# A change to a kernel

A Trainium2 kernel in raw Bass. Each change is traced through the code before it is run; then its result is given, and at the end why.

## The inputs

From the reference program:

~~~python
D_MODEL = 1024
BATCH = 1
SEQ = 512
DEPTH = 1
N_BRANCH = 3
MIX_W = D_MODEL // 2
RWKV_HEAD = 64
RWKV_HEADS = MIX_W // RWKV_HEAD
RWKV_DECAY_RANK = 64
RWKV_A_RANK = 64
RWKV_G_RANK = 128
RWKV_GN_EPS = RWKV_HEAD * 1e-5
S5_GROUP = 16
S5_GROUPS = MIX_W // S5_GROUP
S5_STATE = 64
GLA_HEADS = 4
GLA_DV = MIX_W // GLA_HEADS
GLA_DK = GLA_DV // 2
GLA_GATE_RANK = 16
GLA_GATE_NORM = 16.0
GLA_CHUNK = 64
N_MEM = 256
XA_HEADS = 4
XA_HEAD = D_MODEL // XA_HEADS
D_FF = 2816
CONV_W = 3
NORM_EPS = 1e-6
RWKV_SIZES = (MIX_W, MIX_W, MIX_W, RWKV_DECAY_RANK, RWKV_A_RANK, RWKV_G_RANK)
RWKV_COLS = 3 * MIX_W + RWKV_DECAY_RANK + RWKV_A_RANK + RWKV_G_RANK
S5_COLS = MIX_W
GLA_SIZES = (GLA_HEADS * GLA_DK, GLA_HEADS * GLA_DK, MIX_W, GLA_GATE_RANK, MIX_W)
GLA_COLS = 2 * GLA_HEADS * GLA_DK + 2 * MIX_W + GLA_GATE_RANK
GATE_COLS = N_BRANCH * D_MODEL
IN_SIZES = (RWKV_COLS, S5_COLS, GLA_COLS, GATE_COLS)
N_IN = RWKV_COLS + S5_COLS + GLA_COLS + GATE_COLS
DEPTH_2 = 2
def setup_inputs(seed=0):
    out = dict(first_inputs(seed))
    for name, value in second_inputs(seed + 1).items():
        if name != "x":
            out[name + "_2"] = value
    return out
def setup_inputs(seed=0):
    import zlib
    import numpy as np
    out = dict(_drawn_inputs(seed))
    spreads = {}
    factors = {'rw_w_up': 3.807,
     'rw_a0': 4.933,
     'rw_k_k': 8.0,
     'rw_k_a': 8.0,
     'rw_ln_w': 8.0,
     'rw_ln_b': 8.0,
     's5_a_re': 64.0,
     's5_a_im': 40.856,
     's5_b_re': 58.808,
     's5_b_im': 57.624,
     's5_c_re': 58.96,
     's5_c_im': 57.256,
     's5_log_step': 42.312,
     's5_b_glu': 8.0,
     'gla_norm': 8.0,
     'norm_mem': 8.0,
     'norm_xattn': 8.0,
     'norm_ffn': 3.951,
     'ffn_conv_b': 3.916,
     'ctx_2': 4.053,
     'norm_mix_w_2': 3.673,
     'attn_q_norm_2': 8.0,
     'attn_k_norm_2': 8.0,
     'hgrn_out_norm_2': 6.91,
     'norm_ffn_w_2': 3.218}
    for name, (base, spread) in spreads.items():
        noise = np.random.default_rng([zlib.crc32(name.encode()), seed]).standard_normal(out[name].shape)
        drawn = base * np.exp(spread * noise) if base else spread * noise
        out[name] = __import__('jax').numpy.asarray(drawn.astype(out[name].dtype))
    for name, factor in factors.items():
        out[name] = (out[name] * factor).astype(out[name].dtype)
    return out
~~~

## The kernel

This version passes the check below. Parts that the changes do not touch are left out, as marked.

~~~python
import math
from contextlib import ExitStack, contextmanager
import numpy as np
import concourse.bass as bass
from concourse import mybir
from concourse.alu_op_type import AluOpType as ALU
F32 = mybir.dt.float32
F32R = mybir.dt.float32r
ACT = mybir.ActivationFunctionType
AX = mybir.AxisListType
P = 128
D = 1024
DT = D // P
L = 512
CTX = 256
T = CTX + L
HALF = T // 2
MEM = 256
LAT, CTX_ = slice(CTX, T), slice(0, CTX)
# ... lines 20 to 59 left out
        self.sem, self.base = sem, 0
    def at(self, k, i=None, per=0):
        return self.base + k if i is None else i * per + (self.base + k)
# ... lines 63 to 66 left out
        self.eng, self.sem, self.n, self.i, self.per = eng, count.sem, count.base, None, 0
    def tick(self):
        self.n += 1
        return 1
    def now(self):
        return self.n if self.i is None else self.i * self.per + self.n
# ... lines 73 to 84 left out
        self.counts, self.made = {}, {}
# ... lines 86 to 93 left out
        self.tiles = 0
    def sb(self, name, shape, ctx=None, dtype=F32):
        self.made[name] = self.made.get(name, 0) + 1
        if self.made[name] > 1:
            name += f"_{self.made[name]}"
        return (ctx or self.ctx).enter_context(self.nc.sbuf_tensor(name, shape, dtype))
    def count(self, name):
        if name not in self.counts:
            self.counts[name] = Count(self.ctx.enter_context(self.nc.semaphore(name)))
        return self.counts[name]
    def vec(self, name, t=0, w=1):
        return self.V[:, VCOL[name] + t:VCOL[name] + t + w]
    def const(self, name, a=0, w=None):
        w = dict(CONSTS)[name] if w is None else w
        return self.K[:, CCOL[name] + a:CCOL[name] + a + w]
    @contextmanager
    def stage(self):
        ends = {}
        with self.nc.Block() as block:
            yield block, ends
        for name, k in ends.items():
            self.count(name).base += k
    def engine(self, eng, name, ends):
        return Steps(eng, self.count(name))
# ... lines 118 to 126 left out
    k.V = k.sb("vectors", [P, NV])
    k.K = k.sb("constants", [P, NC_])
    k.X = k.sb("residual", [P, DT, T])
    k.ring = k.sb("ring", [P, 2, SLOT])
    k.MOD = k.sb("modulation", [P, ADA_TILES, 2])
    k.BANKS = k.ctx.enter_context(nc.psum_tensor("banks", [P, 8, 512], F32))
    k.PS = [k.BANKS[:, b, :] for b in range(8)]
# ... lines 134 to 138 left out
        c.base = 8
    k.dve_steps = k.count("vector_steps")
    k.act_steps = k.count("scalar_steps")
# ... lines 142 to 156 left out
        def _(sp):
            sp.dma_start(k.out, k.X[:, :, LAT]).then_inc(stored.sem, 16)
            sp.wait_ge(stored.sem, 16)
# ... lines 160 to 162 left out
        self.hi = k.sb(name + "_high", [P, tiles, width], ctx, F32R)
        self.lo = k.sb(name + "_low", [P, tiles, width], ctx, F32R)
    def at(self, t, cols, rows=slice(0, P)):
        c = slice(cols.start - self.first, cols.stop - self.first)
        return self.hi[rows, t, c], self.lo[rows, t, c]
# ... lines 168 to 183 left out
        before = sum(1 for x in lay.owner[:n % lay.per_slot + 1] if x == name) + (n // lay.per_slot) * len(mine)
        return lay.k.emptied[name].sem, self.value(lay.k.emptied[name].base, len(mine), before)
class Layer:
    def __init__(self, k, section, nslots, tiles, nparts, on, split=False):
        self.k, self.tiles, self.nparts, self.split = k, tiles, nparts, split
# ... lines 189 to 242 left out
    cols = wide // kt
    rounded, ready = k.count("weights_rounded"), k.count("weights_split")
# ... lines 245 to 266 left out
        def made(count, place, n=1):
            s, i, j = place
            return count.at(s * tiles + j + n) if i is None else count.at(s * tiles + j + n, i, lay.body * tiles)
        def low(e, place):
            s, i, j = place
            b = (s * tiles + j) % 2
            e.eng.wait_ge(rounded.sem, made(rounded, place))
            low_part(e, by_k(WL, b), weights((lay.g0 + s) % 2, j), by_k(WH, b))
            e.eng.wait_ge(e.sem, e.now())
            e.eng.sem_inc(ready.sem, 1)
        with k.stage() as (block, ends):
            @block.sync
            def _(sp):
                lay.load_ahead(sp, keep_free)
# ... lines 281 to 336 left out
def norm(k, src, n, cols, gain, dst, scale=None, shift=None, ones="ones", scalefree=False):
    squared, summed, rooted = (k.count(x) for x in ("squared", "squares_summed", "rooted"))
    a, b = cols
    w = b - a
    made, rounded = k.count("norm_made"), k.count("norm_rounded")
# ... lines 342 to 369 left out
            def _(pe):
                for t in range(n):
                    pe.wait_ge(squared.sem, squared.at(t + 1))
                    pe.matmul(k.PS[4][:, 0:w], k.const("ones"), sq[:, t % 2, 0:w],
                              start=(t == 0), stop=(t == n - 1)).then_inc(summed.sem, 1)
# ... lines 375 to 406 left out
    e.eng.activation(out, mean, ACT.Ln, scale=scale, bias=eps[0:out.shape[0], :]).then_inc(e.sem, e.tick())
    e.eng.wait_ge(e.sem, e.now())
    e.eng.activation(out, out, ACT.Exp, scale=-0.5).then_inc(e.sem, e.tick())
# ... lines 410 to 412 left out
    X = k.X
    k.H = H = Split(k, "normed", L, s, first=CTX)
# ... lines 415 to 426 left out
        def _(v):
            v.sem_inc(k.emptied["vector"].sem, 8)
            v.sem_inc(k.emptied["scalar"].sem, 8)
            for x, eps in k.eps.items():
                v.memset(eps[:], x)
# ... lines 432 to 462 left out
        def _(v):
            e = k.engine(v, "vector_steps", ends)
            for t in range(n):
                v.tensor_copy(k.X[:, t, CTX:T], src[:, t, :]).then_inc(e.sem, e.tick())
                v.wait_ge(e.sem, e.now())
            ends["vector_steps"] = n
# ... lines 469 to 474 left out
def at(buf, t, a=None, b=None):
    a = 0 if a is None else a
    b = buf.shape[2] if b is None else b
    if isinstance(t, int):
        return buf[:, t, a:b]
    return buf[:, bass.ds(t, 1), a:b].rearrange("p a n -> p (a n)")
# ... lines 481 to 515 left out
                def _(v):
                    e = k.engine(v, "vector_steps", ends)
                    v.tensor_scalar(OM[:], k.vec("mu", 0, 16), -1.0, 1.0, ALU.mult, ALU.add).then_inc(e.sem, e.tick())
                    v.wait_ge(e.sem, e.now())
                    ends["vector_steps"] = 1
# ... lines 521 to 537 left out
    squashed, made, taken = k.count("squashed"), k.count("products_ready"), k.count("operands_ready")
# ... lines 539 to 545 left out
            def _(sp):
                sp.dma_start(WS[:], k.dram["rw_up"]).then_inc(fetched.sem, 16)
                for n in range(2):
                    ada_load(k, sp, n)
            @block.gpsimd
            def _(g):
                e = k.engine(g, "gpsimd_steps", ends)
                g.memset(CW[:], 0.0).then_inc(e.sem, e.tick())
                g.wait_ge(e.sem, e.now())
                g.sem_inc(cleared.sem, 1)
                ends["gpsimd_steps"] = 1
# ... lines 557 to 636 left out
        EL, EX, EN, BI, V = (buf(x) for x in ("el", "ex", "en", "bi", "v"))
# ... lines 638 to 659 left out
            def _(sp):
                for n in range(2, ADA_GROUPS):
                    sp.wait_ge(ada_used.sem, ada_used.at(n))
                    ada_load(k, sp, n)
                sp.wait_ge(ada_used.sem, ada_used.at(ADA_GROUPS + 1))
                k.load_slot(sp, k.place["gates0"] + 1)
            @block.gpsimd
            def _(g):
                e = k.engine(g, "gpsimd_steps", ends)
                with e.loop(L // C, 1) as i:
                    g.wait_ge(ada_used.sem, ada_used.at(1, i, PER_A))
                    g.tensor_copy(CWC[:], CW[:, :, bass.ds(i * (2 * PER_A), ADA_ROWS + 2 * PER_A)]).then_inc(e.sem, e.tick())
                    g.wait_ge(e.sem, e.now())
                    g.sem_inc(windowed.sem, 1)
                ends["gpsimd_steps"] = e.n - k.pool_steps.base
# ... lines 675 to 844 left out
    operands, products, rooted = k.count("operands_ready"), k.count("products_ready"), k.count("rooted")
# ... lines 846 to 891 left out
            def _(a):
                e = k.engine(a, "scalar_steps", ends)
                for t in range(MT):
                    a.wait_ge(products.sem, products.at(SUMS.index((2, t)) + 1))
                    inverse_root(e, B[:, t % 2, 1, :], k.PS[4 * (t % 2) + 2][:], 1.0 / 64, k.eps[GN_EPS])
                    a.sem_inc(rooted.sem, 1)
                ends["scalar_steps"] = 2 * MT
# ... lines 899 to 902 left out
        def keep(e, t, part, ps, at_):
            e.eng.activation(at(U, t), ps[:], ACT.Copy).then_inc(e.sem, e.tick())
            e.eng.wait_ge(e.sem, e.now())
# ... lines 906 to 915 left out
            def _(v):
                e = k.engine(v, "vector_steps", ends)
                v.tensor_tensor(Y[:], Y[:], S[:], ALU.mult).then_inc(e.sem, e.tick())
                v.wait_ge(e.sem, e.now())
                ends["vector_steps"] = 1
# ... lines 921 to 940 left out
        def _(sp):
            sp.dma_start(SB[:], k.dram["s5b"]).then_inc(fetched.sem, 16)
            sp.dma_start(SC[:], k.dram["s5c"]).then_inc(fetched.sem, 16)
            sp.dma_start(IOTA[:], k.dram["iota"]).then_inc(fetched.sem, 16)
# ... lines 945 to 1007 left out
        ends.update(small_weights_loaded=48, squashed=2, operands_ready=1)
    angles, tables, driven = k.count("angles_ready"), k.count("tables_ready"), k.count("drive_used")
    forced, turned, summed = k.count("products_ready"), k.count("operands_ready"), k.count("exps_ready")
# ... lines 1011 to 1027 left out
            def turn(i):
                x, tau = ANG[:, i % 2], W["tau"][:, i:i + 1]
                a.activation(x[:, 0, :], IOTA[:], ACT.Copy, scale=tau).then_inc(e.sem, e.tick())
                a.activation(x[:, 1, :], IOTA[:], ACT.Identity, scale=tau, bias=k.eps[0.25][:]).then_inc(e.sem, e.tick())
                a.wait_ge(e.sem, e.now())
                a.sem_inc(turns.sem, 1)
# ... lines 1034 to 1111 left out
        ends.update(turns_ready=ST, angles_ready=ST, tables_ready=ST, drive_used=ST, products_ready=ST, operands_ready=ST,
                    exps_ready=ST, exps_used=MT)
# ... lines 1114 to 1118 left out
        def keep(e, t, part, ps, at_):
            e.eng.activation(at(PG, t), ps[:], ACT.Copy).then_inc(e.sem, e.tick())
            e.eng.wait_ge(e.sem, e.now())
# ... lines 1122 to 1126 left out
    fetched, made, out, back = (k.count(x) for x in ("small_weights_loaded", "products_ready", "squashed", "operands_ready"))
# ... lines 1128 to 1132 left out
            def _(sp):
                sp.dma_start(WG[:], k.dram["gk_up"]).then_inc(fetched.sem, 16)
            @block.tensor
            def _(pe):
                pe.wait_ge(fetched.sem, fetched.at(16))
                for t in range(2):
                    mm = pe.matmul(k.PS[t][:], WG[0:16, t * P:t * P + P], GKD[0:16, :])
                mm.then_inc(made.sem, 1)
# ... lines 1141 to 1177 left out
        V, EE = k.sb("glc_v", [P, 2, 4, C], s), k.sb("glc_end", [P, 2, 2, 1], s)
# ... lines 1179 to 1287 left out
    squared, summed, rooted = (k.count(x) for x in ("squared", "squares_summed", "rooted"))
# ... lines 1289 to 1305 left out
            def _(pe):
                pe.wait_ge(squared.sem, squared.at(1))
                for h in range(4):
                    pe.matmul(k.PS[h][:], k.const("ones"), SQ[:, h, :]).then_inc(summed.sem, 1)
            @block.vector
            def _(v):
                e = k.engine(v, "vector_steps", ends)
                v.wait_ge(rooted.sem, rooted.at(1))
                v.scalar_tensor_tensor(OT[:], OT[:], k.vec("gla_norm"), SQ[:], ALU.mult, ALU.mult).then_inc(e.sem, e.tick())
                v.wait_ge(e.sem, e.now())
                v.tensor_tensor(Y[:], OT[:], PG[:, 8:12, :], ALU.mult).then_inc(e.sem, e.tick())
                v.wait_ge(e.sem, e.now())
                ends["vector_steps"] = 2
            ends.update(squared=1, squares_summed=4, rooted=1)
def cross_attention(k):
    X = k.X
    loaded = k.count("inputs_loaded")
    with ExitStack() as s0:
        H = Split(k, "normed", L, s0, first=CTX)
        with ExitStack() as s:
            MN = k.sb("memory", [P, DT, MEM], s)
            KT = k.sb("xa_keys", [P, DT, MEM], s)
            VT = k.sb("xa_values", [P, MEM // P, D], s)
# ... lines 1329 to 1331 left out
                def _(sp):
                    sp.dma_start(MN[:], k.dram["mem"]).then_inc(loaded.sem, 16)
                    sp.wait_ge(loaded.sem, loaded.at(16))
# ... lines 1335 to 1358 left out
class Rows:
    def __init__(self, parts, partition_start=0):
        (self.hi, self.lo), self.partition_start = parts, partition_start
class Job:
    def __init__(self, q, k, keys, queries, v, out):
        self.q, self.k, self.keys, self.queries, self.v, self.out = q, k, keys, queries, v, out
def attention(k, jobs, scale):
    units = [(j, qt) for j, job in enumerate(jobs) for qt in range(job.queries // P)]
    last_of = {}
    for u, (j, qt) in enumerate(units):
        last_of[j] = u
    n_units = len(units)
# ... lines 1371 to 1376 left out
    scored, maxed, exped, normed, turned, kept_s, kept_v, made, taken = (k.count(x) for x in (
        "scores_ready", "maximum_ready", "exps_ready", "probs_ready", "probs_turned", "turned_kept_scalar",
        "turned_kept_vector", "products_ready", "products_taken"))
    with ExitStack() as s:
        PB = k.sb("at_probs", [P, 2, kmax], s)
        PT = k.sb("at_turned", [P, 2, kmax // P, qmax], s)
        OS = k.sb("at_out", [P, 2, qmax], s)
        parted = k.count("output_parted")
        MX, NM, SM, RS = (k.sb("at_" + x, [P, 2], s) for x in ("max", "bias", "sum", "inverse"))
        with k.stage() as (block, ends):
# ... lines 1387 to 1438 left out
            def _(v):
# ... lines 1440 to 1465 left out
                def normalise(u):
                    x = slice(u % 2, u % 2 + 1)
                    probs = PB[:, u % 2, 0:jobs[units[u][0]].keys]
# ... lines 1469 to 1472 left out
                def keep(u):
                    j, qt = units[u]
# ... lines 1475 to 1478 left out
                    v.tensor_copy(PT[:, j % 2, 1:2 * n:2, qt * P:qt * P + P],
                                  k.PS[5][:, 0:n * P].rearrange("p (c n) -> p c n", n=P)).then_inc(kept_v.sem, 1)
# ... lines 1481 to 1492 left out
            def _(g):
                e = k.engine(g, "gpsimd_steps", ends)
                for n, (j, o) in enumerate(outs):
# ... lines 1496 to 1499 left out
                    g.tensor_copy(r.hi, x).then_inc(e.sem, e.tick())
# ... lines 1501 to 1503 left out
                    g.sem_inc(parted.sem, 1)
                ends["gpsimd_steps"] = e.n - k.pool_steps.base
            @block.scalar
            def _(a):
                e = k.engine(a, "scalar_steps", ends)
                def exponentials(u):
                    job = jobs[units[u][0]]
                    b, x = 2 * (u % 2), slice(u % 2, u % 2 + 1)
                    a.wait_ge(maxed.sem, maxed.at(u + 1))
                    if u >= 2:
                        a.wait_ge(turned.sem, turned.at(u - 1))
                    sc = k.BANKS[:].rearrange("p b n -> p (b n)")[:, b * 512:b * 512 + job.keys]
                    a.activation(PB[:, u % 2, 0:job.keys], sc, ACT.Exp, scale=scale, bias=NM[:, x],
                                 accum_out=SM[:, x]).then_inc(e.sem, e.tick())
                    a.wait_ge(e.sem, e.now())
                    a.sem_inc(exped.sem, 1)
                def keep(u):
                    j, qt = units[u]
                    a.wait_ge(turned.sem, turned.at(u + 1))
                    if qt == 0 and j >= 2:
                        a.wait_ge(made.sem, made.at(first_out[j - 1]))
                    n = jobs[j].keys // P // 2
                    a.activation(PT[:, j % 2, 0:2 * n:2, qt * P:qt * P + P],
                                 k.PS[4][:, 0:n * P].rearrange("p (c n) -> p c n", n=P),
                                 ACT.Copy).then_inc(kept_s.sem, 1)
# ... lines 1529 to 1535 left out
            ends.update(output_parted=len(outs), scores_ready=n_units, maximum_ready=n_units, exps_ready=n_units, probs_ready=n_units,
                        probs_turned=n_units, turned_kept_scalar=n_units, turned_kept_vector=n_units,
                        products_ready=len(outs), products_taken=len(outs))
def conv_ffn(k):
    X = k.X
    squashed = k.count("squashed")
    with ExitStack() as s:
        U = Split(k, "ffn_hidden", L, s, first=CTX, tiles=FT)
        with ExitStack() as s1:
            H = Split(k, "normed", L, s1, first=CTX)
# ... lines 1546 to 1575 left out
def both_parts(e, U, t, x):
    hi, lo = at(U.hi, t), at(U.lo, t)
    e.eng.tensor_copy(hi, x).then_inc(e.sem, e.tick())
# ... lines 1579 to 1581 left out
def second_block(k):
    s = k.arena2
    X = k.X
    norm(k, lambda t: X[:, t, LAT], DT, (0, L), lambda t: k.vec("norm_final", t), lambda t: X[:, t, LAT])
    MOD = k.MOD
    GN = k.sb("scaled_gains", [P, 4, DT, 2], s)
    modulation(k, MOD, GN)
    def normed(dst, layer, which, with_ctx=True):
        for c, cols in ((1, LAT), (0, CTX_)):
# ... lines 1591 to 1603 left out
    def swiglu_latent(up, down, layer):
        with ExitStack() as s1:
            U = Split(k, "ffn_hidden", L, s1, first=CTX, tiles=FT)
            with ExitStack() as s2:
                H = Split(k, "normed", L, s2, first=CTX)
# ... lines 1609 to 1625 left out
    def swiglu(H, up, down, layer, parts):
        with ExitStack() as s1:
            U = k.sb("ffn_hidden", [P, FT, T], s1)
            def act(e, t, part, ps, at_):
                a, b = (CTX, T) if part == 0 else (0, CTX)
# ... lines 1631 to 1639 left out
            linear(k, up, [H.operand(LAT), H.operand(CTX_)][:parts], act,
                   on=["scalar", "scalar", "vector", "vector"])
            gated(down, lambda c: lambda kk: U[:, kk, c], layer, 1, parts, kt=FT, tiles=1)
    with ExitStack() as s1:
        H = Split(k, "normed", T, s1)
        normed(H.at, 0, 0)
        gqa(k, H, lambda: gated("wo2", H.operand, 0, 0, 2))
        if k.upto == 20:
            return debug_copy(k, X[:, :, LAT], DT)
        normed(H.at, 0, 1)
        swiglu(H, "ffn_up2", "ffn_down2", 0, 2)
    if k.upto == 21:
        return debug_copy(k, X[:, :, LAT], DT)
    with ExitStack() as s1:
        OH = k.sb("hgrn_out", [P, DT, L], s1)
        with ExitStack() as s2:
            k.H = k.sb("normed", [P, DT, T], s2)
            normed(lambda t, cols: k.H[:, t, cols], 1, 0)
# ... lines 1658 to 1662 left out
    norm(k, lambda t: X[:, t, LAT], DT, (0, L), lambda t: k.vec("final2", t), lambda t: X[:, t, LAT])
def modulation(k, MOD, GN):
    with k.stage() as (block, ends):
        @block.sync
        def _(sp):
            sp.wait_ge(k.count("context_loaded").sem, 16)
        @block.vector
        def _(v):
            e = k.engine(v, "vector_steps", ends)
            for layer in range(2):
                for which in range(2):
                    row = 48 * layer + 24 * which + 8
                    w = k.vec("nffn2" if which else "nmix2", 8 * layer, 8)
                    v.scalar_tensor_tensor(GN[:, 2 * layer + which], MOD[:, row:row + 8, :], 1.0,
                                           w.rearrange("p (t a) -> p t a", a=1).to_broadcast([P, DT, 2]),
                                           ALU.add, ALU.mult).then_inc(e.sem, e.tick())
            v.wait_ge(e.sem, e.now())
            ends["vector_steps"] = 4
# ... lines 1681 to 1688 stand in the diff
                a, b = (CTX, T) if part == 0 else (0, CTX)
                e.eng.activation(at(buf, t, a, b), ps[:, 0:b - a], ACT.Copy).then_inc(e.sem, e.tick())
                e.eng.wait_ge(e.sem, e.now())
            return run
        linear(k, "q2", both, keep(Q), on="scalar")
        linear(k, "k2", both, keep(K), tiles=2, on="scalar")
        def keep_v(e, t, part, ps, at_):
            e.eng.tensor_copy(V[:, part, :], ps[:, 0:256]).then_inc(e.sem, e.tick())
# ... lines 1697 to 1723 stand in the diff
        with k.stage() as (block, ends):
            @block.sync
            def _(sp):
                sp.dma_start(ROPE[:], k.dram["rope"]).then_inc(fetched.sem, 16)
            ends["small_weights_loaded"] = 16
            def halves(x):
                return x.rearrange("p (a n) -> p a n", a=2)
# ... lines 1731 to 1736 stand in the diff
                    a.activation(SQ[:, x % 2], halves(tiles[x][0]), ACT.Square).then_inc(e.sem, e.tick())
                    a.wait_ge(e.sem, e.now())
                    a.sem_inc(squared.sem, 1)
                square(0)
                for x in range(n):
                    if x + 1 < n:
# ... lines 1743 to 1756 stand in the diff
                def sums(x):
                    pe.wait_ge(squared.sem, squared.at(x + 1))
                    if x >= 2:
                        pe.wait_ge(logged.sem, logged.at(x - 1))
                    for c in range(2):
                        mm = pe.matmul(k.PS[2 * (x % 2) + c][:, 0:T // 2], k.const("pair"), SQ[:, x % 2, c, :])
                    mm.then_inc(summed.sem, 1)
                for x in range(n):
                    sums(x)
                for x in range(n):
                    pe.wait_ge(normed.sem, normed.at(x + 1))
                    if x >= 2:
                        pe.wait_ge(turned.sem, turned.at(x - 1))
                    pe.matmul(k.PS[4 + x % 2], k.const("swap"), tiles[x][0][:, LAT]).then_inc(swapped.sem, 1)
            @block.vector
            def _(v):
                e = k.engine(v, "vector_steps", ends)
                def rope(x):
                    q = tiles[x][0][:, LAT]
                    v.wait_ge(swapped.sem, swapped.at(x + 1))
                    if x == 0:
                        v.wait_ge(fetched.sem, fetched.at(16))
                    v.tensor_tensor(RT[:], k.PS[4 + x % 2], ROPE[:, 1, :], ALU.mult).then_inc(e.sem, e.tick())
                    v.tensor_tensor(q, q, ROPE[:, 0, :], ALU.mult).then_inc(e.sem, e.tick())
                    v.wait_ge(e.sem, e.now())
                    v.tensor_tensor(q, q, RT[:], ALU.add).then_inc(e.sem, e.tick())
                    v.wait_ge(e.sem, e.now())
# ... lines 1784 to 1797 stand in the diff
    H = k.H
    NCH, NC_CTX, NC_LAT = T // C, CTX // C, L // C
    NS = C // SUB
    heads = DT
    g0 = k.place["hgrn"]
# ... lines 1803 to 1810 left out
    for d in range(2):
        USES += [("v_tok", d, b, "scalar") for b in range(3)] + [("scores", d, 0, "vector")]
        USES += [("k_tok", d, b, "vector") for b in range(3)] + [("update", d, b, "vector") for b in range(3)]
# ... lines 1814 to 1816 left out
    where = {u[:3]: x for x, u in enumerate(USES) if u}
    per_owner = {o: sum(1 for u in USES if u and u[3] == o) for o in ("vector", "scalar")}
# ... lines 1819 to 1822 left out
    def cleared(x, hp):
# ... lines 1824 to 1828 left out
        return n["cleared_by_" + o].sem, value("cleared_by_" + o, per_owner[o], sum(
            1 for u in USES[:x + 1] if u and u[3] == o) + h_off * per_owner[o], hp)
    with ExitStack() as s:
        def sb(name, shape):
            return k.sb("hg_" + name, shape, s)
        LB, ONE_LB, LT = sb("lb", [P, DT]), sb("one_less_lb", [P, DT]), sb("lb_t", [P, 3, DT])
        QS, GS = sb("q", [P, 2, L]), sb("gate", [P, 2, L])
        FS, KS, VS = (sb(x, [P, 2, 2, T]) for x in ("decay", "k", "v"))
        QD, QF = sb("q_sub", [P, 2, L]), sb("q_full", [P, 2, L])
        KI = [sb(f"k_sub{b}", [P, 2, NC_LAT, SUB * (b + 1)]) for b in range(NS)]
        KE = sb("k_end", [P, T])
        EE = sb("ends", [P, 2, NCH])
        KT, VT = sb("k_tok", [C, NCH, P]), sb("v_tok", [C, NCH, P])
        AT = sb("scores", [C, 2, NC_LAT, C])
        SS = sb("states", [P, NCH - 1, P])
        O, SQ = sb("o", [P, L]), sb("sq", [P, L])
        done, back = k.count("squashed"), k.count("operands_ready")
        with k.stage() as (block, ends):
            @block.vector
            def _(v):
                e = k.engine(v, "vector_steps", ends)
# ... lines 1850 to 1856 left out
                v.tensor_tensor(LT[:, 1, :], l0, LT[:, 0, :], ALU.subtract).then_inc(e.sem, e.tick())
                v.wait_ge(e.sem, e.now())
                v.tensor_tensor(LT[:, 2, :], l1, LT[:, 0, :], ALU.subtract).then_inc(e.sem, e.tick())
# ... lines 1860 to 1864 left out
                v.reciprocal(LT[:, 1, :], LT[:, 1, :]).then_inc(e.sem, e.tick())
# ... lines 1866 to 1872 left out
            def _(a):
                e = k.engine(a, "scalar_steps", ends)
                a.wait_ge(back.sem, back.at(1))
                a.activation(LT[:, 1:3, :], LT[:, 1:3, :], ACT.Exp).then_inc(e.sem, e.tick())
                a.wait_ge(e.sem, e.now())
                a.sem_inc(done.sem, 1)
                ends["scalar_steps"] = 1
            ends.update(squashed=1, operands_ready=1)
        ROUNDS = 3
        ACCS = [(0, 0), (1, 0), (2, 0), (2, 1), (3, 0), (3, 1), (4, 0), (4, 1)]
        NA = len(ACCS)
        cols_of = (LAT, CTX_)
        with k.stage() as (block, ends):
            @block.sync
            def _(sp):
                for h in range(heads):
                    for x, last in enumerate((4, NA)):
                        sp.wait_ge(n["projected"].sem, NA * h + last)
                        k.load_slot(sp, g0 + 2 * h + x + 2)
            @block.tensor
            def _(pe):
                def project(hp, first, last):
# ... lines 1895 to 1897 left out
                    for half in range(first, last):
                        x = half // 2
                        j, part = ACCS[x]
# ... lines 1901 to 1908 left out
                        for kk in range(DT // 2 * (half % 2), DT // 2 * (half % 2 + 1)):
                            w = (kk * 3 + j % 3) * P
                            mm = pe.matmul(k.PS[x % 4][:, 0:c.stop - c.start], k.ring[:, parity, w:w + P], H[:, kk, c],
                                           start=(kk == 0), stop=(kk == DT - 1))
                        if half % 2:
                            mm.then_inc(n["projected"].sem, 1)
# ... lines 1915 to 1922 left out
                def filled(mm):
                    mm.then_inc(n["bank_filled"].sem, 1)
                def mix(hp, nxt):
# ... lines 1926 to 1928 left out
                    for d in range(2):
                        for b in range(3):
                            ps = fill(hp, ("v_tok", d, b))
                            for c in range(4):
                                ch = 4 * b + c
                                mm = pe.transpose(ps[0:C, c * P:c * P + P], VS[:, pb, d, ch * C:ch * C + C],
# ... lines 1935 to 1940 left out
                        for c in range(NC_LAT):
                            for b in range(NS):
                                t0 = c * C + b * SUB
                                mm = pe.matmul(ps[0:SUB * (b + 1), t0:t0 + SUB], KI[b][:, d, c, :], QD[:, d, t0:t0 + SUB])
# ... lines 1945 to 1948 left out
                        for b in range(3):
                            ps = fill(hp, ("k_tok", d, b))
                            for c in range(4 if b < 2 else 3):
                                ch = 4 * b + c
                                mm = pe.transpose(ps[0:C, c * P:c * P + P], KE[:, ch * C:ch * C + C], k.const("ident"))
# ... lines 1954 to 1959 left out
                        for b in range(3):
                            ps = fill(hp, ("update", d, b))
                            for c in range(4 if b < 2 else 3):
                                ch = 4 * b + c
                                mm = pe.matmul(ps[:, c * P:c * P + P], KT[:, ch, :], VT[:, ch, :])
                            filled(mm)
                        project(nxt, *((14, 16) if d else (10, 12)))
                        pe.wait_ge(*cleared(where[("update", d, 2)], hp))
                        counted_turn(k, pe)
                        ps = fill(hp, ("out", d, 0))
                        for c in range(NC_LAT):
                            o = ps[:, c * C:c * C + C]
                            pe.matmul(o, SS[:, NC_CTX - 1 + c, :], QF[:, d, c * C:c * C + C], start=True, stop=False)
                            mm = pe.matmul(o, VT[:, NC_CTX + c, :], AT[:, d, c, :], start=False, stop=True)
# ... lines 1974 to 1986 left out
            def _(a):
                e = k.engine(a, "scalar_steps", ends)
                def project(hp, first, last):
# ... lines 1990 to 1992 left out
                    for x in range(first, last):
                        j, part = ACCS[x]
# ... lines 1995 to 1998 left out
                        if j == 0:
                            a.activation(QS[:, pb, :], ps, ACT.Copy).then_inc(e.sem, e.tick())
# ... lines 2001 to 2184 left out
    swap = np.zeros((P, P))
# ... lines 2186 to 2214 left out
def slots(w, tiles, n=None):
# ... lines 2216 to 2221 left out
    vec = {"norm_mix": columns(a["norm_mix"]), "mu": columns(a["rw_mu"], 16)}
# ... lines 2223 to 2228 left out
        vec[n] = columns(a[m])
# ... lines 2230 to 2237 left out
    vec["q_norm"] = columns(np.tile(a["attn_q_norm_2"].reshape(-1), 2))
    vec["k_norm"] = columns(np.tile(a["attn_k_norm_2"].reshape(-1), 2))
# ... lines 2240 to 2299 left out
~~~

## The check

Each version is built for the chip and then run in the instruction-level simulator with its race detector on. The run must end, and the outputs must be finite and agree with the reference within bounds. A version can fail by a data race, a semaphore race, a deadlock, NaN or inf, wrong values, a read of memory that it has not written, or a refusal by the build. The simulator fills memory that was never written with NaN and refuses most reads of bytes that still belong to an earlier tile. The race detector takes semaphore waits and drains, with what follows from them, as order. Queue order serves between TensorE's matmuls and transposes, except in the row-tile case below; on another engine it does not order a compute instruction's write after an earlier compute instruction's read, whatever the distance. It also counts as data races, when nothing orders them, two engines on one PSUM bank and 32-partition quadrant, reads included; two matmuls from different row tiles of one tiling mode into one bank and quadrant; and two Pool instructions in which different Q7 cores both read or both write the same 16 partitions, the cores being counted from each operand's start partition. A wait on an engine's compute instruction covers its earlier compute instructions. Most reads of SBUF or PSUM bytes last written under another tensor's name are refused, padding included.

## Change 1, to the kernel above

~~~diff
--- before.py
+++ after.py
@@ -1681,8 +1681,10 @@
 def gqa(k, H, project):
     with ExitStack() as s:
         Q = k.sb("gq_queries", [P, DT, T], s)
-        K = k.sb("gq_keys", [P, 2, T], s)
         V = k.sb("gq_values", [P, T // P, 256], s)
+        KH, KL = (k.sb("gq_keys_" + x, [P, 4, T], s, F32R) for x in ("high", "low"))
+        s1 = s.enter_context(ExitStack())
+        K = k.sb("gq_keys", [P, 2, T], s1)
         both = [H.operand(LAT), H.operand(CTX_)]
         def keep(buf):
             def run(e, t, part, ps, at_):
@@ -1697,27 +1699,224 @@
             e.eng.wait_ge(e.sem, e.now())
         linear(k, "v2", [H.operand(slice(m * P, m * P + P)) for m in range(T // P)], keep_v, tiles=1,
                weights_move=True)
-        tiles = [(Q[:, t, :], "q_norm") for t in range(DT)] + [(K[:, t, :], "k_norm") for t in range(2)]
-        heads_norm_rope(k, tiles)
-        jobs = []
-        for cols, keys in ((LAT, T), (CTX_, CTX)):
-            for t in range(DT):
-                for p in range(2):
-                    r, kv = slice(64 * p, 64 * p + 64), 2 * (t // 4) + p
-                    jobs.append(Job(q=[Q[r, t, cols]], k=[K[r, t // 4, 0:keys]], keys=keys,
-                                    queries=cols.stop - cols.start,
-                                    v=[lambda c, kv=kv: V[:, c, 64 * kv:64 * kv + 64]],
-                                    out=[Rows(H.at(t, cols, r), 64 * p)]))
-        attention(k, jobs, 1.0 / 8)
+        tiles = [(K[:, t, :], "k_norm") for t in range(2)] + [(Q[:, t, :], "q_norm") for t in range(DT)]
+        heads_norm_rope(k, tiles, KH, KL)
+        s1.close()
+        pair_attention(k, Q, KH, KL, V, H, 1.0 / 8)
     project()
-def heads_norm_rope(k, tiles):
+def pair_attention(k, Q, KH, KL, V, H, scale):
+    pairs = [(t, LAT, T) for t in range(DT)] + [(t, CTX_, CTX) for t in range(DT)]
+    groups = [(j, qt) for j, (t, cols, keys) in enumerate(pairs) for qt in range((cols.stop - cols.start) // P)]
+    units = [(g, p) for g in range(len(groups)) for p in range(2)]
+    first_group, last_group = {}, {}
+    for g, (j, qt) in enumerate(groups):
+        first_group.setdefault(j, g)
+        last_group[j] = g
+    n_units, n_groups, n_pairs = len(units), len(groups), len(pairs)
+    scored, maxed, exped, inverted, normed, turned, kept_s, kept_v, multiplied, made, high_taken, low_taken = (
+        k.count(x) for x in ("scores_ready", "maximum_ready", "exps_ready", "sums_inverted", "probs_ready", "probs_turned",
+                             "turned_kept_scalar", "turned_kept_vector", "group_multiplied", "products_ready",
+                             "output_high_taken", "products_taken"))
+    rounded, parted = k.count("queries_rounded"), k.count("queries_parted")
+    with ExitStack() as s:
+        QS = k.sb("pa_queries", [P, 2, 2, L], s, F32R)
+        PB = k.sb("pa_probs", [P, 3, T], s)
+        PT = k.sb("pa_turned", [P, 2, 2, T // P, P], s)
+        MX, NM, SM, RS = (k.sb("pa_" + x, [P, 4], s) for x in ("max", "bias", "sum", "inverse"))
+        flat = k.BANKS[:].rearrange("p b n -> p (b n)")
+        def of(u):
+            g, p = units[u]
+            j, qt = groups[g]
+            t, cols, keys = pairs[j]
+            return g, p, j, qt, t, cols, keys
+        def split_at(keys):
+            n = keys // P
+            return n, (n * 2 + 2) // 3 if n > 2 else 1
+        def rows(p):
+            return slice(64 * p, 64 * p + 64)
+        with k.stage() as (block, ends):
+            @block.tensor
+            def _(pe):
+                def score(u):
+                    g, p, j, qt, t, cols, keys = of(u)
+                    if qt == 0 and p == 0:
+                        pe.wait_ge(parted.sem, parted.at(j + 1))
+                    if u >= 2:
+                        pe.wait_ge(exped.sem, exped.at(u - 1))
+                    b, kv = 2 * (u % 2), 2 * (t // 4) + p
+                    q = QS[:, j % 2, p, qt * P:qt * P + P]
+                    for c in range(0, keys, 512):
+                        w = min(512, keys - c)
+                        pe.matmul(k.PS[b + c // 512][:, 0:w], q, KH[:, kv, c:c + w], start=True, stop=False)
+                        mm = pe.matmul(k.PS[b + c // 512][:, 0:w], q, KL[:, kv, c:c + w], start=False, stop=True)
+                    mm.then_inc(scored.sem, 1)
+                def turn(u):
+                    keys = of(u)[6]
+                    n, a = split_at(keys)
+                    pe.wait_ge(normed.sem, normed.at(u + 1))
+                    if u:
+                        pe.wait_ge(kept_s.sem, kept_s.at(u))
+                        pe.wait_ge(kept_v.sem, kept_v.at(u))
+                    for c in range(n):
+                        x = c if c < a else c - a
+                        mm = pe.transpose(k.PS[4 + (c >= a)][:, x * P:x * P + P],
+                                          PB[:, u % 3, c * P:c * P + P], k.const("ident"))
+                    mm.then_inc(turned.sem, 1)
+                def multiply(g):
+                    j, qt = groups[g]
+                    t, cols, keys = pairs[j]
+                    pe.wait_ge(kept_s.sem, kept_s.at(2 * g + 2))
+                    pe.wait_ge(kept_v.sem, kept_v.at(2 * g + 2))
+                    if qt == 0 and j >= 2:
+                        pe.wait_ge(high_taken.sem, high_taken.at(j - 1))
+                        pe.wait_ge(low_taken.sem, low_taken.at(j - 1))
+                    n = keys // P
+                    for c in range(n):
+                        for p in range(2):
+                            kv = 2 * (t // 4) + p
+                            mm = pe.matmul(k.PS[6 + j % 2][rows(p), qt * P:qt * P + P], V[:, c, 64 * kv:64 * kv + 64],
+                                           PT[:, g % 2, p, c, :], start=(c == 0), stop=(c == n - 1))
+                    mm.then_inc(multiplied.sem, 1)
+                    if g == last_group[j]:
+                        pe.wait_ge(multiplied.sem, multiplied.at(g + 1))
+                        pe.sem_inc(made.sem, 1)
+                score(0)
+                score(1)
+                for u in range(n_units + 3):
+                    if u + 2 < n_units:
+                        score(u + 2)
+                    if u % 2 == 1 and u >= 3 and (u - 3) // 2 < n_groups:
+                        multiply((u - 3) // 2)
+                    if u < n_units:
+                        turn(u)
+            @block.vector
+            def _(v):
+                e = k.engine(v, "vector_steps", ends)
+                def part(j):
+                    t, cols, keys = pairs[j]
+                    w = cols.stop - cols.start
+                    v.wait_ge(rounded.sem, rounded.at(j + 1))
+                    for p in range(2):
+                        v.tensor_tensor(QS[rows(1 - p), j % 2, p, 0:w], Q[rows(p), t, cols],
+                                        QS[rows(p), j % 2, p, 0:w].bitcast(F32), ALU.subtract).then_inc(e.sem, e.tick())
+                    v.wait_ge(e.sem, e.now())
+                    v.sem_inc(parted.sem, 1)
+                def maximum(u):
+                    keys = of(u)[6]
+                    b, x = 2 * (u % 2), slice(u % 4, u % 4 + 1)
+                    v.wait_ge(scored.sem, scored.at(u + 1))
+                    v.tensor_reduce(MX[:, x], flat[:, b * 512:b * 512 + keys], AX.X, ALU.max).then_inc(e.sem, e.tick())
+                    v.wait_ge(e.sem, e.now())
+                    v.tensor_scalar(NM[:, x], MX[:, x], -scale, None, ALU.mult).then_inc(maxed.sem, 1)
+                def invert(u):
+                    x = slice(u % 4, u % 4 + 1)
+                    v.wait_ge(exped.sem, exped.at(u + 1))
+                    v.reciprocal(RS[:, x], SM[:, x]).then_inc(inverted.sem, 1)
+                def keep(u):
+                    g, p, j, qt, t, cols, keys = of(u)
+                    n, a = split_at(keys)
+                    v.wait_ge(turned.sem, turned.at(u + 1))
+                    if p == 0 and g >= 2:
+                        v.wait_ge(multiplied.sem, multiplied.at(g - 1))
+                    v.tensor_copy(PT[:, g % 2, p, a:n, :],
+                                  k.PS[5][:, 0:(n - a) * P].rearrange("p (c n) -> p c n", n=P)).then_inc(kept_v.sem, 1)
+                def low(j):
+                    t, cols, keys = pairs[j]
+                    hi, lo = H.at(t, cols)
+                    v.wait_ge(high_taken.sem, high_taken.at(j + 1))
+                    v.tensor_tensor(lo, k.PS[6 + j % 2][:, 0:cols.stop - cols.start], hi.bitcast(F32),
+                                    ALU.subtract).then_inc(low_taken.sem, 1)
+                part(0)
+                part(1)
+                maximum(0)
+                for u in range(n_units + 6):
+                    if u + 1 < n_units:
+                        maximum(u + 1)
+                    if u < n_units:
+                        invert(u)
+                    if 1 <= u <= n_units:
+                        keep(u - 1)
+                    if u < n_units and units[u] == (first_group[groups[units[u][0]][0]], 1):
+                        j = groups[units[u][0]][0]
+                        if 1 <= j and j + 1 < n_pairs:
+                            part(j + 1)
+                    if u >= 5 and (u - 5) % 2 == 0 and (u - 5) // 2 < n_groups:
+                        g = (u - 5) // 2
+                        if g == last_group[groups[g][0]]:
+                            low(groups[g][0])
+                v.wait_ge(low_taken.sem, low_taken.at(n_pairs))
+                ends["vector_steps"] = e.n - k.dve_steps.base
+            @block.gpsimd
+            def _(g):
+                for u in range(n_units):
+                    x = slice(u % 4, u % 4 + 1)
+                    probs = PB[:, u % 3, 0:of(u)[6]]
+                    g.wait_ge(inverted.sem, inverted.at(u + 1))
+                    g.tensor_scalar(probs, probs, RS[:, x], 1.0, ALU.mult, ALU.mult).then_inc(normed.sem, 1)
+            @block.scalar
+            def _(a):
+                e = k.engine(a, "scalar_steps", ends)
+                def part(j):
+                    t, cols, keys = pairs[j]
+                    w = cols.stop - cols.start
+                    if j >= 2:
+                        a.wait_ge(scored.sem, scored.at(2 * last_group[j - 2] + 2))
+                    for p in range(2):
+                        a.activation(QS[rows(p), j % 2, p, 0:w], Q[rows(p), t, cols], ACT.Copy).then_inc(e.sem, e.tick())
+                    a.wait_ge(e.sem, e.now())
+                    a.sem_inc(rounded.sem, 1)
+                def exponentials(u):
+                    keys = of(u)[6]
+                    b, x = 2 * (u % 2), slice(u % 4, u % 4 + 1)
+                    a.wait_ge(maxed.sem, maxed.at(u + 1))
+                    if u >= 3:
+                        a.wait_ge(turned.sem, turned.at(u - 2))
+                    a.activation(PB[:, u % 3, 0:keys], flat[:, b * 512:b * 512 + keys], ACT.Exp, scale=scale, bias=NM[:, x],
+                                 accum_out=SM[:, x]).then_inc(e.sem, e.tick())
+                    a.wait_ge(e.sem, e.now())
+                    a.sem_inc(exped.sem, 1)
+                def keep(u):
+                    g, p, j, qt, t, cols, keys = of(u)
+                    n, c = split_at(keys)
+                    a.wait_ge(turned.sem, turned.at(u + 1))
+                    if p == 0 and g >= 2:
+                        a.wait_ge(multiplied.sem, multiplied.at(g - 1))
+                    a.activation(PT[:, g % 2, p, 0:c, :], k.PS[4][:, 0:c * P].rearrange("p (c n) -> p c n", n=P),
+                                 ACT.Copy).then_inc(kept_s.sem, 1)
+                def high(j):
+                    t, cols, keys = pairs[j]
+                    a.wait_ge(made.sem, made.at(j + 1))
+                    a.activation(H.at(t, cols)[0], k.PS[6 + j % 2][:, 0:cols.stop - cols.start],
+                                 ACT.Copy).then_inc(high_taken.sem, 1)
+                part(0)
+                part(1)
+                exponentials(0)
+                for u in range(n_units + 6):
+                    if u + 1 < n_units:
+                        exponentials(u + 1)
+                    if 1 <= u <= n_units:
+                        keep(u - 1)
+                    if u < n_units and units[u] == (first_group[groups[units[u][0]][0]], 1):
+                        j = groups[units[u][0]][0]
+                        if 1 <= j and j + 1 < n_pairs:
+                            part(j + 1)
+                    if u >= 5 and (u - 5) % 2 == 0 and (u - 5) // 2 < n_groups:
+                        g = (u - 5) // 2
+                        if g == last_group[groups[g][0]]:
+                            high(groups[g][0])
+                ends["scalar_steps"] = e.n - k.act_steps.base
+            ends.update(scores_ready=n_units, maximum_ready=n_units, exps_ready=n_units, sums_inverted=n_units,
+                        probs_ready=n_units, probs_turned=n_units, turned_kept_scalar=n_units, turned_kept_vector=n_units,
+                        group_multiplied=n_groups, products_ready=n_pairs, output_high_taken=n_pairs,
+                        products_taken=n_pairs, queries_rounded=n_pairs, queries_parted=n_pairs)
+def heads_norm_rope(k, tiles, KH, KL):
     squared, summed, rooted, normed, swapped, turned = (k.count(x) for x in (
         "squared", "squares_summed", "rooted", "operands_ready", "products_ready", "products_taken"))
-    logged = k.count("logs_ready")
+    logged, keyed = k.count("logs_ready"), k.count("keys_rounded")
     n = len(tiles)
     with ExitStack() as s:
         SQ = k.sb("hn_squares", [P, 2, 2, T // 2], s)
-        RS = k.sb("hn_roots", [P, n, 2, T // 2], s)
+        RS = k.sb("hn_roots", [P, 2, 2, T // 2], s)
         RT = k.sb("hn_turned", [P, L], s)
         ROPE = k.sb("hn_cos_sin", [P, 2, L], s)
         fetched = k.count("small_weights_loaded")
@@ -1731,6 +1930,7 @@
             @block.scalar
             def _(a):
                 e = k.engine(a, "scalar_steps", ends)
+                a.preload_act_table_set("natural_log_exp_and_others")
                 def square(x):
                     if x >= 2:
                         a.wait_ge(summed.sem, summed.at(x - 1))
@@ -1743,14 +1943,24 @@
                         square(x + 1)
                     a.wait_ge(summed.sem, summed.at(x + 1))
                     b = 2 * (x % 2)
-                    a.activation(RS[:, x], k.BANKS[:, b:b + 2, 0:T // 2], ACT.Ln, scale=1.0 / 64,
+                    if x >= 2:
+                        a.wait_ge(normed.sem, normed.at(x - 1))
+                    a.activation(RS[:, x % 2], k.BANKS[:, b:b + 2, 0:T // 2], ACT.Ln, scale=1.0 / 64,
                                  bias=k.eps[NORM_EPS][:]).then_inc(e.sem, e.tick())
                     a.wait_ge(e.sem, e.now())
                     a.sem_inc(logged.sem, 1)
-                for x in range(n):
-                    a.activation(RS[:, x], RS[:, x], ACT.Exp, scale=-0.5).then_inc(e.sem, e.tick())
+                    a.activation(RS[:, x % 2], RS[:, x % 2], ACT.Exp, scale=-0.5).then_inc(e.sem, e.tick())
                     a.wait_ge(e.sem, e.now())
                     a.sem_inc(rooted.sem, 1)
+                    if x in (3, 4):
+                        m = x - 3
+                        a.wait_ge(turned.sem, turned.at(m + 1))
+                        for p in range(2):
+                            own, other = slice(64 * p, 64 * p + 64), slice(64 - 64 * p, 128 - 64 * p)
+                            for r in (own, other):
+                                a.activation(KH[r, 2 * m + p, :], tiles[m][0][own, :], ACT.Copy).then_inc(e.sem, e.tick())
+                        a.wait_ge(e.sem, e.now())
+                        a.sem_inc(keyed.sem, 1)
                 ends["scalar_steps"] = e.n - k.act_steps.base
             @block.tensor
             def _(pe):
@@ -1784,14 +1994,23 @@
                     v.sem_inc(turned.sem, 1)
                 for x, (q, gain) in enumerate(tiles):
                     v.wait_ge(rooted.sem, rooted.at(x + 1))
-                    v.scalar_tensor_tensor(halves(q), halves(q), k.vec(gain), RS[:, x], ALU.mult, ALU.mult).then_inc(e.sem, e.tick())
+                    v.scalar_tensor_tensor(halves(q), halves(q), k.vec(gain), RS[:, x % 2], ALU.mult, ALU.mult).then_inc(e.sem, e.tick())
                     v.wait_ge(e.sem, e.now())
                     v.sem_inc(normed.sem, 1)
                     if x:
                         rope(x - 1)
+                    if x in (5, 6):
+                        m = x - 5
+                        v.wait_ge(keyed.sem, keyed.at(m + 1))
+                        for p in range(2):
+                            own, other = slice(64 * p, 64 * p + 64), slice(64 - 64 * p, 128 - 64 * p)
+                            for r in (own, other):
+                                v.tensor_tensor(KL[r, 2 * m + p, :], tiles[m][0][own, :], KH[own, 2 * m + p, :].bitcast(F32),
+                                                ALU.subtract).then_inc(e.sem, e.tick())
+                        v.wait_ge(e.sem, e.now())
                 rope(n - 1)
                 ends["vector_steps"] = e.n - k.dve_steps.base
-            ends.update(logs_ready=n, squared=n, squares_summed=n, rooted=n, operands_ready=n, products_ready=n, products_taken=n)
+            ends.update(keys_rounded=2, logs_ready=n, squared=n, squares_summed=n, rooted=n, operands_ready=n, products_ready=n, products_taken=n)
 STEPS_A = 1 + 2 * 7 + 1 + 10 + 3 + 1 + 3 + 2
 STEPS_V = 2 + 2 * 6 + 2 * (1 + 6 + 1 + 4 + 3 + 11 + 1) + 3
 def hgrn(k, OH):
~~~

### Trace

1. Hunks in order.
- `gqa`: adds `KH`, `KL` as [P, 4, T] F32R. `K` moves to a nested stack `s1`. `tiles` becomes two K tiles, then eight Q tiles. The `Job` list is replaced by `pair_attention`.
- `pair_attention` is new: `QS`, `PB` (3 slots), `PT`, and four [P, 4] statistics. Banks 0-3 hold scores, 4-5 turned probabilities, 6-7 outputs. It uses fourteen counts.
- `heads_norm_rope`: adds the count `keys_rounded`. `RS` shrinks from n slots to 2.
- Scalar block, top: a table preload.
- Scalar block, loop: for x >= 2 a wait on `normed`. Exp and the `rooted` increment move into the same loop as Ln. At x = 3, 4 it waits on `turned`, then writes `KH` and raises `keyed`.
- Vector block: reads `RS[:, x % 2]`. At x = 5, 6 it waits on `keyed` and writes `KL`.
- `ends` gains `keys_rounded=2`.

2. Space. Added while the projections run: `KH` and `KL` at 4 * 768 * 4 = 12288 bytes each, 24576 in all. In `heads_norm_rope`, `RS` falls from 10 * 2 * 384 * 4 = 30720 to 6144 bytes, so that stage does not grow. In the attention stage, `QS` is 8192, `PB` 9216 and `PT` 12288 bytes. The old stage had `PB` 6144, `PT` 24576 and `OS` 4096. `K` is released before it. The scratch of `linear` and the size of `SLOT` are left out, so the total for the projections cannot be formed.

3. Key split operands. `KH[r, 2 * m + p, :]` is written for both row halves from `tiles[m][0][own, :]`. `KL[r, ...]` subtracts `KH[own, ...]` from `tiles[m][0][own, :]`. Both SBUF inputs start at the same partition, 0 or 64, so the Trainium skill's warning in "VectorE: DVE Perf Modes" about two inputs in different quadrants does not apply. The index 2m + p equals `2 * (t // 4) + p` used by `score`.

4. Reuse of `RS`. Does Ln of tile x overwrite roots that vector still needs? Slot x % 2 was last read by the norm of tile x-2, which raises `normed` to x-1. Scalar has `a.wait_ge(normed.sem, normed.at(x - 1))` before Ln. That orders the reuse, but it makes scalar depend on vector inside the loop, where before it did not.

5. What vector needs to progress, with n = 10. Trip x waits for `rooted.at(x + 1)`, normalises, raises `normed`, then runs `rope(x - 1)` if x > 0. `rope(0)` begins with `v.wait_ge(swapped.sem, swapped.at(x + 1))`, which is `swapped` = 1. Only after it do `turned` = 1 and vector trip 2 come.

6. Who raises `swapped`? The tensor block is printed whole, between the two hunks. It runs `for x in range(n): sums(x)` to the end, then a second loop `for x in range(n): pe.wait_ge(normed.sem, normed.at(x + 1))` with the swap matmul and `.then_inc(swapped.sem, 1)`. So the first swap is issued only after `sums(9)`. `sums(9)` waits for `squared.at(10)` and `logged.at(8)`. An engine's wait holds the instructions behind it in its own stream, so the swap cannot pass it.

7. First trips by hand.
- Scalar, before the loop: `square(0)`, `squared` = 1.
- Scalar x = 0: `square(1)`, `squared` = 2; waits `summed` 1; Ln, `logged` = 1; Exp, `rooted` = 1.
- Tensor: `sums(0)`, `sums(1)`. Vector trip 0: `normed` = 1.
- Scalar x = 1: `square(2)` after `summed` 1; waits `summed` 2; `logged` = 2, `rooted` = 2.
- Vector trip 1: `normed` = 2, then `rope(0)` waits for `swapped` = 1 and stops.
- Scalar x = 2: `square(3)` after `summed` 2; `squared` = 4; waits `summed` 3; `normed` 1 is met; `logged` = 3, `rooted` = 3.
- Scalar x = 3: `square(4)` after `summed` 3; `squared` = 5; waits `summed` 4; `normed` 2 is met; `logged` = 4, `rooted` = 4. Then `x in (3, 4)` with m = 0 gives `a.wait_ge(turned.sem, turned.at(1))`.
- Tensor: `sums(4)` waits `squared` 5 and `logged` 3, both met, so `summed` = 5. `sums(5)` waits for `squared` 6.

8. Can anything release this state? `squared` 6 comes from `square(5)`, which scalar calls at x = 4, after its wait for `turned` 1. `turned` 1 comes from `rope(0)`, which needs `swapped` 1. `swapped` 1 comes from tensor after `sums(9)`, which lies behind `sums(5)` and `squared` 6. The cycle is scalar, vector, tensor, scalar. Might a counter start above its base and satisfy a wait early? `.at(k)` adds the base accumulated from each stage's `ends`, so each wait asks for this stage's own increments. Nothing else in this stage is printed as raising `swapped` or `turned`; sync only loads `ROPE`.

9. Is the key wait alone to blame? Without it, scalar x = 4 would wait for `normed.at(3)`. That needs vector trip 2, which is behind the same `rope(0)`. By then `square(5)` has run, so `squared` is 6, yet `sums(6)` needs 7. The cycle closes a second time through the shortened `RS`. In the earlier kernel Ln used a slot per tile and scalar waited on no `normed` or `turned` there, so all ten sums completed before the swaps mattered.

10. `pair_attention`, briefly. `maximum(u + 1)` waits `scored` u+2. `score(u + 2)` waits `exped` u+1, which guards reuse of banks 0-3. `PB` slot u % 3 is rewritten after `turned.at(u - 2)`, the turn of unit u-3. The output bank j % 2 waits for both `high_taken` and `low_taken` at j-1. `low` reads the bank after `high_taken`, so scalar and vector do not meet on it. `part(j)` rewrites `QS` after the last score of pair j-2. Vector's `part` follows `rounded`. No fault appears here, and this stage is reached only if the earlier one ends.

11. Weighing. The wait cycle in `heads_norm_rope` depends on no timing: every schedule arrives at scalar waiting for `turned` 1, vector for `swapped` 1, and tensor for `squared` 6. What remains open is a build refusal, from space during the projections or from the new preload call, whose builder behaviour is not shown; no printed line supports one. The forecast is a deadlock in `heads_norm_rope`.

Verdict before the run: it deadlocks (chance of passing: 2 in 100).

### Result

The version deadlocked.

~~~text
DeadlockException: Deadlock detected!
simulate(): machine quiescent with 9 timeline(s) still parked — deadlock:
  Core 0: DVE waits for PE, PE waits for ACT, ACT waits for DVE.
  The program has branches, so an instruction said to be still to come may never run.
  Core 0: DVE is stuck at I-11045 (EventSemaphore, just before kernel.py:1989): products_ready (Sem116) is 170 and must be >= 171. PE I-11007 (Matmult, kernel.py:1980) would add 1, but comes 15 instructions after I-10987, where PE is stuck; 25 more instructions would add to it.
  Core 0: PE is stuck at I-10987 (EventSemaphore, just before kernel.py:1972): squared (Sem111) is 62 and must be >= 63. ACT I-10894 (EventSemaphore, just before kernel.py:1948) would add 1, but comes 6 instructions after I-10885, where ACT is stuck; 52 more instructions would add to it.
  Core 0: ACT is stuck at I-10885 (Activation, kernel.py:1961): products_taken (Sem142) is 8 and must be >= 9. DVE I-11051 (EventSemaphore, just before kernel.py:1997) would add 1, but comes 4 instructions after I-11045, where DVE is stuck; 25 more instructions would add to it.
  Core 0: PL is stuck at I-11172 (EventSemaphore, just before kernel.py:1855): barrier_Pool_Activation_PE_DVE_SP_gather (Sem96) is 1 and must be >
~~~

## Trying a fix

Steps 6 to 8 found this cycle. DVE needs `products_ready` 171 (`swapped` 1), PE `squared` 63 (`sums(5)`), ACT `products_taken` 9 (`turned` 1). Interleaving `sums` and swaps on PE releases both ACT waits, including step 9's, while keeping the two-slot `RS`. The message's Pool line is cut.

~~~diff
--- before.py
+++ after.py
@@ -1972,7 +1972,8 @@
                         mm = pe.matmul(k.PS[2 * (x % 2) + c][:, 0:T // 2], k.const("pair"), SQ[:, x % 2, c, :])
                     mm.then_inc(summed.sem, 1)
+                sums(0)
                 for x in range(n):
-                    sums(x)
-                for x in range(n):
+                    if x + 1 < n:
+                        sums(x + 1)
                     pe.wait_ge(normed.sem, normed.at(x + 1))
                     if x >= 2:
~~~

Tensor now issues `sums(x + 1)` and then swap x. Scalar trip x needs sums only through x and `normed` x-1; `rope(0)` gets its swap before scalar trip 3 asks for `turned` 1, so the waits descend. Counts and space stay as they were, and sums and swaps use separate banks. The main risk is a fault in `pair_attention`, which has not run yet; its waits, recounted, show none. Chance of passing: 85 in 100.

The patched version passed the check.

The pass confirms that `sums` and swaps in turn end the deadlock with the two-slot `RS` and both scalar waits kept, and that `pair_attention` passes the check; the patched version was not run on a chip. It cures the fault. It gives up the run-ahead of the sums: `sums(x + 2)` now also stands behind `normed` x+1 and, from x = 2, `turned` x-1. That the wait on `normed` alone would deadlock was not run.

## Why change 1 failed

Deciding rule, from the code and the message: a wait holds every later instruction of its stream, so a loop placed whole before another puts all its waits in front of the second loop's increments. Before the change, the loop with Ln waited on neither `normed` nor `turned`, and `RS` had n slots, so all ten sums could finish before any swap. A chip would hang too: no schedule satisfies the waits, and the Trainium skill's "Debugging Trainium Hangs" names unsatisfiable semaphore waits as a usual cause.

The trace in hindsight. The forecast was right. Step 7 decided it, with step 6 giving the order of the tensor stream and step 8 closing the circle; all three hold.

Step 9's second circle, `normed.at(3)` at x = 4, was never reached by a run. The patched version keeps that wait and passes: with the swaps interleaved, `rope(0)` can finish and vector trip 2 follows. Step 2 left the projection space open and step 11 left the preload call open; the simulator ran the failing program into `heads_norm_rope`, so the build refused neither. Step 10's reading of `pair_attention` was not tested by the failing run; the pass of the patched version bears it out.

To carry over. When a change makes one engine wait inside a loop for a result that passes through another engine's later loop, run all the streams by hand for the first trips. Check that the producer of each awaited increment does not stand behind work that the waiting engine has still to supply.
